# A change to a kernel

A Trainium2 kernel in raw Bass. Each change is traced through the code before it is run; then its result is given, and at the end why.

## The inputs

From the reference program:

~~~python
D_MODEL = 1024
BATCH = 1
SEQ = 512
DEPTH = 2
N_A = DEPTH // 2
N_B = DEPTH - N_A
POOL_WINDOWS = (2, 4, 8, 16)
POOL_GROUPS = len(POOL_WINDOWS)
GROUP_W = D_MODEL // POOL_GROUPS
MLA_HEADS = 8
QK_NOPE = 128
QK_ROPE = 64
V_HEAD = 128
Q_RANK = 768
KV_RANK = 256
ROPE_THETA = 10000.0
ATTN_SCALE = 1.0 / math.sqrt(QK_NOPE + QK_ROPE)
Q_BLOCK = 128
PEER_HEADS = 8
N_KEYS = 128
N_EXPERTS = N_KEYS * N_KEYS
PEER_TOPK = 16
PEER_DQ = 256
PEER_DHALF = PEER_DQ // 2
TOKEN_CHUNK = 128
PLE_DIM = 256
EPS = 1e-6
kernel_name = 'yoco_pool_mla_peer_ple_trunk'
_drawn_inputs = setup_inputs
def setup_inputs(seed: int = 0) -> dict:
    key = jax.random.key(seed)
    ks = jax.random.split(key, 24)
    f32 = jnp.float32
    def nrm(k, shape, fan_in):
        return jax.random.normal(k, shape, f32) * (fan_in ** -0.5)
    def gain(k, shape):
        return 1.0 + 0.02 * jax.random.normal(k, shape, f32)
    D = D_MODEL
    return {
        'x': jax.random.normal(ks[0], (BATCH, SEQ, D), f32),
        'p': jax.random.normal(ks[1], (DEPTH, BATCH, SEQ, PLE_DIM), f32),
        'positions': jax.random.randint(ks[2], (BATCH, 1), 0, 1024, jnp.int32) + jnp.arange(SEQ, dtype=jnp.int32)[None, :],
        'mix_norm': gain(ks[3], (DEPTH, D)),
        'ffn_norm': gain(ks[4], (DEPTH, D)),
        'pool_w': nrm(ks[5], (N_A, POOL_GROUPS, GROUP_W, GROUP_W), GROUP_W),
        'pool_scale': gain(ks[6], (N_A, D)),
        'kv_in_norm': gain(ks[7], (D,)),
        'w_dkv': nrm(ks[8], (D, KV_RANK + QK_ROPE), D),
        'kv_norm': gain(ks[9], (KV_RANK,)),
        'w_ukv': nrm(ks[10], (KV_RANK, MLA_HEADS * (QK_NOPE + V_HEAD)), KV_RANK),
        'w_dq': nrm(ks[11], (N_B, D, Q_RANK), D),
        'q_norm': gain(ks[12], (N_B, Q_RANK)),
        'w_uq': nrm(ks[13], (N_B, Q_RANK, MLA_HEADS * (QK_NOPE + QK_ROPE)), Q_RANK),
        'w_o': nrm(ks[14], (N_B, MLA_HEADS * V_HEAD, D), MLA_HEADS * V_HEAD),
        'peer_wq': nrm(ks[15], (DEPTH, D, PEER_HEADS * PEER_DQ), D),
        'peer_keys': nrm(ks[16], (DEPTH, PEER_HEADS, 2, N_KEYS, PEER_DHALF), PEER_DHALF),
        'peer_u': nrm(ks[17], (DEPTH, N_EXPERTS, D), D),
        'peer_v': nrm(ks[18], (DEPTH, N_EXPERTS, D), PEER_HEADS),
        'ple_norm': gain(ks[19], (DEPTH, D)),
        'ple_wg': nrm(ks[20], (DEPTH, D, D), D),
        'ple_wp': nrm(ks[21], (DEPTH, PLE_DIM, D), PLE_DIM),
        'final_norm': gain(ks[22], (D,)),
    }
def setup_inputs(seed=0):
    import zlib
    import numpy as np
    out = dict(_drawn_inputs(seed))
    spreads = {}
    factors = {'kv_in_norm': 8.0, 'kv_norm': 7.98, 'q_norm': 8.0, 'ple_norm': 7.437, 'final_norm': 2.819}
    for name, (base, spread) in spreads.items():
        noise = np.random.default_rng([zlib.crc32(name.encode()), seed]).standard_normal(out[name].shape)
        drawn = base * np.exp(spread * noise) if base else spread * noise
        out[name] = __import__('jax').numpy.asarray(drawn.astype(out[name].dtype))
    for name, factor in factors.items():
        out[name] = (out[name] * factor).astype(out[name].dtype)
    return out
~~~

## The kernel

This version passes the check below. Parts that the changes do not touch are left out, as marked.

~~~python
import numpy as np
import concourse.bass as bass
from concourse import mybir
from contextlib import ExitStack
F32 = mybir.dt.float32
BF16 = mybir.dt.bfloat16
I32 = mybir.dt.int32
U32 = mybir.dt.uint32
ALU = mybir.AluOpType
ACT = mybir.ActivationFunctionType
AX = mybir.AxisListType.X
P = 128
S, D, DEPTH = 512, 1024, 2
NC = S // P
DB = D // P
PAIRS = DEPTH * NC
WINDOWS = (2, 4, 8, 16)
GW = D // len(WINDOWS)
H, NOPE, ROPE, VH = 8, 128, 64, 128
HEAD_PAIRS = H // 2
HALF = ROPE // 2
QR, KVR = 768, 256
SCALE = 1.0 / float(np.sqrt(NOPE + ROPE))
PH, TOPK = 8, 16
KSEL = PH * TOPK
# ... lines 26 to 30 left out
PIECE = 2048
GROUP = 2
SLOTS = 8
# ... lines 34 to 36 left out
STEP = "step"
# ... lines 38 to 53 left out
C_WIDTH = C_EPS + 1
FULL_ROWS, SHORT = 4, 4
# ... lines 56 to 64 stand in the diff
    return stages_of(["enorm", "gates", "add"], g0, n)
def residual(g):
    return stages_of(["residual"], g, 1)
def ask_first(g0, n):
    return stages_of(["fnorm", "asks0"], g0, n) + rank(g0, 0)
def ask_second(g0, n):
    return stages_of(["asks1"], g0, n)
def keys_values(g0):
    return stages_of(["latent", "keys", "dq", "uq"], g0, 2)
# ... lines 74 to 82 stand in the diff
    residual(2) + attention(4) + ask_first(4, 2),
    residual(3) + ask_second(4, 2) + embed(2, 2) + keys_values(6),
    residual(4) + attention(6) + ask_first(6, 2),
    residual(5) + ask_second(6, 2) + embed(4, 2),
# ... lines 87 to 93 stand in the diff
    rank(4, 1) + rank(5, 0) + rank(5, 1),
    [],
# ... lines 96 to 98 left out
END = residual(7) + embed(7, 1)
SCHEDULE = START + [st for beside, step in zip(BESIDE, STEPS) for st in beside + step] + END
# ... lines 101 to 105 left out
PARTS = {
    "pool": lambda g, n: [3] + [6, 6] * n + [3],
    "fnorm": lambda g, n: [4] + [4] * n + [2],
    "trig": lambda g, n: [6, 0],
    "asks0": lambda g, n: [5 * n] + [6 * n] * 3 + [4 * n] * 2,
# ... lines 111 to 116 stand in the diff
    "add": lambda g, n: [5 * n, 4, 1, 1],
    "latent": lambda g, n: [2, 4, 5, 10, 4, 3, 2],
# ... lines 119 to 124 left out
}
def incs(stage, g0, n):
# ... lines 127 to 135 stand in the diff
        "uq": dict(m_copied=1, b_copied=1),
        "uqp": dict(m_copied=1, b_copied=1, t_filled=n, t_copied=n),
# ... lines 138 to 146 left out
def totals():
    count, at = {}, {}
    for st in SCHEDULE:
        at[st[:2]] = dict(count)
        for name, n in incs(*st).items():
            count[name] = count.get(name, 0) + n
# ... lines 153 to 160 stand in the diff
PIECES = {}
for _stage, _g, _n in SCHEDULE:
# ... lines 163 to 169 left out
def homes():
    found, ringed, first = [], [], {}
    for (name, g0, i), n in PIECES.items():
# ... lines 173 to 179 left out
        else:
            r = len(ringed)
            found.append(("ring", r % RING, r // RING, ringed[r - RING] if r >= RING else None, False))
# ... lines 183 to 197 stand in the diff
        placed[at].append(("beside", st, part))
    return placed
def run_between(stages, gather, close_pair=None):
    running, spread = {}, {"main": None, "beside": None}
    def step(lane):
        if spread[lane]:
            (stage, g0, n), part = spread[lane]
            ended = next(running[stage, g0, n], "ended")
            if ended != STEP:
                assert part < len(PARTS[stage](g0, n)) - 1 or ended == "ended", (stage, part)
                spread[lane] = None
# ... lines 209 to 211 left out
    def begin(lane, st, part):
        finish("main")
        if lane == "beside":
            finish("beside")
        stage, g0, n = st
        if stage in stages:
            if part == 0:
                running[st] = stages[stage](g0, n)
            spread[lane] = st, part
            step(lane)
    def run_all(sts):
        for st in sts:
# ... lines 224 to 230 stand in the diff
            for lane, st, part in parts:
                begin(lane, st, part)
# ... lines 233 to 241 left out
def trunk(nc, consts, pools, gcols, gains, positions, x, pT, uv, weights, keys, out):
    ctx = ExitStack()
    with ctx:
        def sb(name, shape, dt=F32):
            return ctx.enter_context(nc.sbuf_tensor(name, shape, dt))
        def sem(name):
            return ctx.enter_context(nc.semaphore(name))
        W2 = GROUP * P
        X = sb("X", [P, NC, D])
        KV = sb("KV", [P, 2 * NC * D])
# ... lines 252 to 260 stand in the diff
        gc = sb("gc", [P, G_WIDTH])
        gain = sb("gain", [P, D])
        HP = sb("HP", [P, HPB, D])
        A = sb("A", [P, 2, D])
        TT = sb("TT", [P, DB, W2])
        TU = sb("TU", [P, DB, W2])
        SC = sb("SC", [P, PIECE])
        SD = sb("SD", [P, PIECE])
# ... lines 269 to 273 left out
        rstd = sb("rstd", [P, TOTAL["normed"]])
# ... lines 275 to 286 left out
        best = sb("best", [P, PH, TOPK])
        pos_u = sb("pos_u", [P, PH, TOPK], U32)
        half_f = sb("half_f", [P, 2, KSEL])
        shifted = sb("shifted", [P, PH, TOPK])
# ... lines 291 to 293 left out
        nmax = sb("nmax", [P, NC * H])
        asum = sb("asum", [P, NC * H])
# ... lines 296 to 301 stand in the diff
        inv = cst[:, C_INV:C_INV + HALF]
        eps = cst[:, C_EPS:C_EPS + 1]
# ... lines 304 to 306 left out
        M = ps("M", D)
        T = ps("T", D)
# ... lines 309 to 314 stand in the diff
        ckvT = SD[:, 640:640 + 2 * W2].rearrange(blocks, b=2)
        qpe = [SD[:, 512 * i:512 * (i + 1)] for i in range(2)]
        rtmp = SD[:, 1536:2048]
        QT = TU
        QPT = A[0:ROPE, :, :].rearrange("p a (b t) -> p (a b) t", t=W2)
        keysT = TU[:, :, :].rearrange("p k (a t) -> p (k a) t", t=P)
        prob = SC[:, :].rearrange("p (k e s) -> p k e s", k=2, e=2)
        probT = SD[:, 0:D].rearrange("p (e s) -> p e s", e=2)
        adiag = SD[:, D:D + 2 * P].rearrange("p (e t) -> p e t", e=2)
# ... lines 324 to 330 stand in the diff
                    "slot": [sem(f"slot_loaded{i}") for i in range(SLOTS)]}
        keys_loaded = sem("keys_loaded")
        pt_loaded = sem("pt_loaded")
        gain_loaded = sem("gain_loaded")
        weights_used = sem("weights_used")
        normed = sem("normed")
        hat_ready, hp_ready, x_ready = sem("hat_ready"), sem("hp_ready"), sem("x_ready")
        t_filled = sem("t_filled")
        t_copied, m_copied, b_copied = sem("t_copied"), sem("m_copied"), sem("b_copied")
        squared, mixed, pooled = sem("squared"), sem("mixed"), sem("pooled")
# ... lines 341 to 343 left out
        gate_shifted, gate_exped = sem("gate_shifted"), sem("gate_exped")
        idx_ready, gate_ready = sem("idx_ready"), sem("gate_ready")
        rows_loaded = [sem(f"rows_loaded{i}") for i in range(SLOTS)]
        dotted, gelued, weighted, diag_ready = sem("dotted"), sem("gelued"), sem("weighted"), sem("diag_ready")
        pe_added, dve_added = sem("pe_added"), sem("dve_added")
        out_ready, out_stored = sem("out_ready"), sem("out_stored")
        dve_steps = sem("dve_steps")
        trig_shifted, trig_done = sem("trig_shifted"), sem("trig_done")
        copied = (m_copied, b_copied)
        def used(name, g0, i):
# ... lines 354 to 369 stand in the diff
                if name == "ple_wp":
                    width, c = size["add", g0] * P, g0 % NC
                    if groups:
                        sp.wait_ge(weights_used, last_wp)
                    sp.dma_start(pt[:, :, 0:width], pT[g0 // NC, :, :, c * P:c * P + width]).then_inc(pt_loaded, 16)
                    groups, last_wp = groups + 1, n + 1
                where, h, loads, had, there = HOMES[n]
                if where == "ring" and had is not None:
                    sp.wait_ge(weights_used, had + 1)
                if where == "KV" and not there and i == 0:
                    next_ffn = NC + 2 if name == "ple_wg" else g0
                    sp.wait_ge(x_ready, before("x_ready", "fnorm", next_ffn))
                if not there:
# ... lines 383 to 407 stand in the diff
                            pool.wait_ge(weights_used, s - FIRST_SLOT + 1)
                    elif on_dve(n - SLOTS):
                        pool.wait_ge(dve_added, adds_on_dve(n - SLOTS))
                    else:
                        pool.wait_ge(pe_added, adds_on_pe(n - SLOTS))
# ... lines 413 to 417 left out
        def _(pe):
# ... lines 419 to 422 left out
            def transposes(src, n, width=P, at=0):
                for b in range(n):
                    last = nc.tensor.transpose(T[0:width, at + b * P:at + (b + 1) * P],
                                               src[:, b * width:(b + 1) * width], ident)
                return last
# ... lines 428 to 432 left out
            def products(g0, n, name, pieces, lhsT, kb, cols, at=lambda i: i * 256):
                for i in pieces:
                    wp = piece(name, g0, i)
                    for ch in range(n):
                        if ch:
                            yield STEP
                        last = product(MB[ch][:, at(i):at(i) + cols], lhsT, ch, wp, kb, cols)
                    last.then_inc(weights_used, 1)
# ... lines 441 to 444 left out
            def pool_stage(g0, n):
                for i in range(n):
# ... lines 447 to 452 stand in the diff
                        wnd = b // 2
                        dst = T[:, b * P:(b + 1) * P]
# ... lines 455 to 457 left out
                        last = nc.tensor.matmul(dst, hpool[:, g % 2, b * P:(b + 1) * P],
                                                poolm[:, 1 if g else 0, wnd, :], start=(g == 0), stop=True)
                    last.then_inc(t_filled, 1)
                    yield
                    pe.wait_ge(t_copied, before("t_copied", "pool", g0) + i + 1)
                    if i:
                        pe.wait_ge(x_ready, before("x_ready", "pool", g0) + i)
                    else:
                        wait_mb("pool", g0, 1)
# ... lines 467 to 477 stand in the diff
                    pe.wait_ge(t_copied, before("t_copied", "fnorm", g0) + i)
                    transposes(HP[:, (g0 + i) % HPB, :], DB).then_inc(t_filled, 1)
            def asks_stage(half, g0, n):
                stage, width = f"asks{half}", n * P
                def queries(p):
                    dst, name = ((B, "b_copied"), (M, "m_copied"))[p % 2]
# ... lines 484 to 669 left out
            def gather(n):
# ... lines 671 to 674 left out
                if n == mine[0] and g:
                    pe.wait_ge(x_ready, before("x_ready", "residual", g - 1) + 1)
                s = k % SLOTS
                pe.wait_ge(diag_ready, adds_on_pe(n))
                for half in range(2):
                    last = nc.tensor.matmul(acc[:, half * 512:half * 512 + 512],
                                            diag[adds_on_pe(n) % DIAGS][:],
                                            slot[s][:, D + half * 512:D + half * 512 + 512],
# ... lines 683 to 689 stand in the diff
            def norm(stage, g0, src, width, i=0):
# ... lines 691 to 694 left out
                nc.scalar.activation(rms[:, n:n + 1], ss[:, n:n + 1], ACT.Sqrt, bias=eps, scale=1.0 / width
# ... lines 696 to 715 stand in the diff
                    nc.scalar.activation(TT[:, :, i * P:(i + 1) * P], T[:, :].rearrange(blocks, t=P), ACT.Copy
                                         ).then_inc(t_copied, 1)
            def asks_stage(half, g0, n):
                stage = f"asks{half}"
                for p in range(4):
                    yield
                    act.wait_ge(weights_used, used("wq", g0, 4 * half + p))
                    if p >= 2:
                        act.wait_ge(t_filled, before("t_filled", stage, g0) + p - 1)
                    nc.scalar.activation(asked[:, p % 2, :, 0:n * P],
                                         (B, M)[p % 2][:, :].rearrange("p (e t) -> p e t", e=2)[:, :, 0:n * P],
                                         ACT.Copy).then_inc((b_copied, m_copied)[p % 2], 1)
            def trig_stage(g, n):
# ... lines 729 to 740 stand in the diff
                    norm("latent", g0, X[:, (g0 + i) % NC, :], D, i)
# ... lines 742 to 820 left out
            def add_stage(g0, n):
                yield
                yield
                if g0 >= NC:
                    for i in range(n):
                        act.wait_ge(x_ready, before("x_ready", "add", g0) + i + 1)
                        norm("add", g0, X[:, (g0 + i) % NC, :], D, i)
                    yield
                    for i in range(n):
                        c = (g0 + i) % NC
                        act.wait_ge(out_ready, c + 1)
# ... lines 832 to 845 stand in the diff
                nc.scalar.activation(w[:, s:s + 1], act_a[:, s:s + 1], ACT.Copy, scale=gate[:, g % HPB, k:k + 1]
                                     ).then_inc(weighted, 1)
                if not on_dve(n):
                    act.wait_ge(weighted, n + 1)
# ... lines 850 to 855 stand in the diff
        @block.vector
        def _(dve):
            steps = [0]
            def step(ins):
                ins.then_inc(dve_steps, 1)
                steps[0] += 1
            def settle():
                dve.wait_ge(dve_steps, steps[0])
            def reciprocal_rms(stage, g0, i=0):
                n = norm_number(stage, g0, i)
                dve.wait_ge(normed, n + 1)
# ... lines 867 to 869 left out
            def columns(at, n):
                return gc[:, at:at + n].unsqueeze(2).broadcast_to([P, n, P])
            def pool_stage(g0, n):
                def mix(i):
                    g = g0 + i
# ... lines 875 to 890 stand in the diff
                mix(0)
                for i in range(n):
                    yield
# ... lines 894 to 910 stand in the diff
                step(nc.vector.max(tops[:, 0:8], values))
                settle()
                step(nc.vector.match_replace(left, tops[:, 0:8], values, LOW))
                step(nc.vector.max_index(places[:, 0:8], tops[:, 0:8], values))
                settle()
                step(nc.vector.max(tops[:, 8:16], left))
                settle()
                return nc.vector.max_index(places[:, 8:16], tops[:, 8:16], left)
            def asks_stage(half, g0, n):
                stage = f"asks{half}"
                yield
                for p in range(4):
                    yield
                    dve.wait_ge(t_filled, before("t_filled", stage, g0) + p + 1)
                    j = p % 2
                    for r in range(2 * n):
# ... lines 927 to 929 left out
                        if r < 2 * n - 1:
# ... lines 931 to 941 stand in the diff
                    place[:, :].unsqueeze(1).broadcast_to([P, 2 * nh, TOPK]), ALU.bitwise_or))
                cand = SC[:, 0:nh * CANDS].rearrange("p (h c) -> p h c", h=nh)
                left = SC[:, D:D + nh * CANDS].rearrange("p (h c) -> p h c", h=nh)
                for rows, cols, at in ((slice(0, FULL_ROWS), TOPK, slice(0, FULL)),
                                       (slice(FULL_ROWS, TOPK), SHORT, slice(FULL, CANDS))):
                    count = rows.stop - rows.start
                    step(nc.vector.tensor_tensor(
                        cand[:, :, at].rearrange("p h (i j) -> p h i j", j=cols),
                        top[:, i, hs, 0, rows].unsqueeze(3).broadcast_to([P, nh, count, cols]),
# ... lines 951 to 995 stand in the diff
                step(nc.vector.reduce_sum(gsum[:, hs], shifted[:, hs, :], axis=AX))
# ... lines 997 to 999 left out
                nc.vector.tensor_tensor(gate[:, g % HPB, ks].rearrange("p (h k) -> p h k", h=nh), shifted[:, hs, :],
# ... lines 1001 to 1006 stand in the diff
                magic = float(np.float32(1.5 * 2 ** 23))
# ... lines 1008 to 1166 left out
            def add_stage(g0, n):
                yield
                dve.wait_ge(weights_used, used("ple_wp", g0, 0))
                for i in range(n):
                    name = ("m_copied", "b_copied")[i]
                    dve.wait_ge(copied[i], before(name, "add", g0))
                    nc.vector.tensor_tensor(A[:, i, :], A[:, i, :], MB[i][:, :], ALU.mult).then_inc(copied[i], 1)
                    yield STEP
                for i in range(n):
                    c, name = (g0 + i) % NC, ("m_copied", "b_copied")[i]
                    dve.wait_ge(copied[i], before(name, "add", g0) + 1)
                    nc.vector.tensor_tensor(X[:, c, :], X[:, c, :], A[:, i, :], ALU.add).then_inc(x_ready, 1)
                    if i < n - 1:
                        yield STEP
                if g0 >= NC:
# ... lines 1182 to 1188 stand in the diff
                        nc.vector.scalar_tensor_tensor(outs[c], X[:, c, :], r, gain[:, :], ALU.mult, ALU.mult
# ... lines 1190 to 1196 stand in the diff
            def add_late():
                while late:
# ... lines 1199 to 1203 left out
                    nc.vector.scalar_tensor_tensor(Xc, slot[s][:, D:2 * D], w[:, s:s + 1], Xc,
                                                   ALU.mult, ALU.add).then_inc(dve_added, 1)
            def gather(n):
# ... lines 1207 to 1209 left out
                nc.vector.tensor_tensor_reduce(
                    out=slot[s][:, 0:D], in0=slot[s][:, 0:D], in1=HP[:, g % HPB, :], scale=1.0, scalar=0.0,
                    op0=ALU.mult, op1=ALU.add, accum_out=a[:, s:s + 1]).then_inc(dotted, 1)
# ... lines 1213 to 1215 left out
            def close_pair(g):
                add_late()
# ... lines 1218 to 1224 stand in the diff
    c = np.zeros((P, C_WIDTH), np.float32)
    c[:, C_IDENT:C_IDENT + P] = np.eye(P)
# ... lines 1227 to 1230 left out
    pools = np.zeros((P, 3, len(WINDOWS), P), np.float32)
# ... lines 1232 to 1243 left out
def kernel(x, p, positions, mix_norm, ffn_norm, pool_w, pool_scale, kv_in_norm, w_dkv, kv_norm, w_ukv,
# ... lines 1245 to 1248 left out
     w_o, peer_wq, peer_keys, peer_u, peer_v, ple_norm, ple_wg, ple_wp, final_norm) = (
        np.asarray(v) for v in (
            x, p, positions, mix_norm, ffn_norm, pool_w, pool_scale, kv_in_norm, w_dkv, kv_norm, w_ukv, w_dq, q_norm,
            w_uq, w_o, peer_wq, peer_keys, peer_u, peer_v, ple_norm, ple_wg, ple_wp, final_norm))
    consts, pools = shape_constants()
    arrays = {
# ... lines 1255 to 1262 stand in the diff
    }
    for l in range(DEPTH):
# ... lines 1265 to 1296 left out
~~~

## The check

Each version is built for the chip and then run in the instruction-level simulator with its race detector on. The run must end, and the outputs must be finite and agree with the reference within bounds. A version can fail by a data race, a semaphore race, a deadlock, NaN or inf, wrong values, a read of memory that it has not written, or a refusal by the build. The simulator fills memory that was never written with NaN and refuses most reads of bytes that still belong to an earlier tile.

## Change 1, to the kernel above

~~~diff
--- before.py
+++ after.py
@@ -56,9 +56,15 @@
 FULL = FULL_ROWS * TOPK
 CANDS = FULL + (TOPK - FULL_ROWS) * SHORT
 G_KV, G_MIX1, G_PLE, G_CKV, G_Q = 0, DB, 2 * DB, 4 * DB, 4 * DB + KVR // P
-G_WIDTH = G_Q + QR // P
+G_MIX0 = G_Q + QR // P
+G_FFN0 = G_MIX0 + DB
+G_WIDTH = G_FFN0 + DB
 def stages_of(names, g0, n):
     return [(name, g0, n) for name in names]
+RANKS = {"rank0": (0, 4), "rank1": (4, 4), "rank_a": (0, 1), "rank_b": (1, 1), "rank_c": (2, 2)}
+def ranks_of(g):
+    names = ("rank_a", "rank_b", "rank_c", "rank1") if g == 0 else ("rank0", "rank1")
+    return {RANKS[name][0] * TOPK: name for name in names}
 def rank(g, half):
     return stages_of([f"rank{half}"], g, 1)
 def embed(g0, n):
@@ -74,9 +80,9 @@
 def attention(g0):
     return (stages_of(["uqp"], g0, 2) + stages_of(["heads"], g0, 1) + stages_of(["heads"], g0 + 1, 1) +
             stages_of(["wo"], g0, 2))
-START = stages_of(["pool"], 0, 1) + ask_first(0, 1)
+START = stages_of(["pool", "fnorm", "asks0", "rank_a"], 0, 1)
 STEPS = [
-    (ask_second(0, 1) + stages_of(["pool"], 1, 1) + stages_of(["pool"], 2, 2) + ask_first(1, 1) +
+    (ask_second(0, 1) + stages_of(["pool"], 1, 3) + ask_first(1, 1) +
      stages_of(["trig"], 0, 1)),
     residual(0) + ask_second(1, 1) + ask_first(2, 2),
     residual(1) + ask_second(2, 2) + embed(0, 2) + keys_values(4),
@@ -87,7 +93,7 @@
     residual(6) + embed(6, 1),
 ]
 BESIDE = [
-    rank(0, 1),
+    stages_of(["rank_b", "rank_c"], 0, 1) + rank(0, 1),
     rank(1, 1),
     rank(2, 1) + rank(3, 0) + rank(3, 1),
     [],
@@ -111,6 +117,9 @@
     "asks1": lambda g, n: [5 * n] + [6 * n] * 3 + [3 * n] * 2,
     "rank0": lambda g, n: [10, 10],
     "rank1": lambda g, n: [10, 10],
+    "rank_a": lambda g, n: [3, 3],
+    "rank_b": lambda g, n: [3, 3],
+    "rank_c": lambda g, n: [5, 5],
     "residual": lambda g, n: [2, 0],
     "enorm": lambda g, n: [4] + [4] * n + [2],
     "gates": lambda g, n: [5 * n] * 4 + [2],
@@ -127,9 +136,8 @@
     second = 1 if n == 2 else 0
     return {
         "pool": dict(normed=n, t_filled=n, t_copied=n, x_ready=n, pooled=n - 1),
-        "fnorm": dict(normed=n, hp_ready=n, t_filled=n, t_copied=n),
-        "rank0": dict(idx_ready=1),
-        "rank1": dict(idx_ready=1),
+        "fnorm": dict(normed=n, hp_ready=n, t_filled=n if g0 else 2, t_copied=n if g0 else 2),
+        **{name: dict(idx_ready=1) for name in RANKS},
         "latent": dict(normed=2 * n, hat_ready=n, t_filled=n + 1, t_copied=n + 1, m_copied=1, b_copied=1),
         "keys": dict(m_copied=2, b_copied=2),
         "dq": dict(normed=n, m_copied=1, b_copied=1, t_filled=n, t_copied=n),
@@ -153,8 +161,8 @@
     return at, count
 AT, TOTAL = totals()
 EMBED_GROUPS = [g0 for s, g0, n in SCHEDULE if s == "enorm"]
-KEY_GROUPS = [g0 for i, (s, g0, n) in enumerate(SCHEDULE) if s == "asks0" and any(
-    t in ("pool", "latent") for t, _, _ in SCHEDULE[max([0] + [j for j in range(i) if SCHEDULE[j][0] == "asks0"]):i])]
+KEY_GROUPS = [g0 for i, (s, g0, n) in enumerate(SCHEDULE) if s == "asks0" and (g0 == 0 or any(
+    t == "latent" for t, _, _ in SCHEDULE[max([0] + [j for j in range(i) if SCHEDULE[j][0] == "asks0"]):i]))]
 PLACE = {g0 + i: i for s, g0, n in SCHEDULE if s == "fnorm" for i in range(n)}
 def before(name, stage, g0):
     return AT[stage, g0].get(name, 0)
@@ -183,15 +191,24 @@
             ringed.append(n)
     return found
 HOMES = homes()
+STARTED = 3
+START_PARTS = [(st, part) for st in START
+               for part in range(STARTED if st[0] == "asks0" else len(PARTS[st[0]](*st[1:])))]
+LATER = [(0, "main", "asks0", 3), (2, "beside", "rank_b", 0), (3, "beside", "rank_b", 1), (5, "main", "asks0", 4),
+         (8, "main", "asks0", 5), (10, "beside", "rank_c", 0), (13, "beside", "rank_c", 1)]
 def placed_parts(g):
     placed, done = [[] for _ in range(KSEL)], 0
     begin, last = DVE_HEAD - 1, KSEL - 18
+    if g == 0:
+        begin = LATER[-1][0]
+        for at, lane, name, part in LATER:
+            placed[at].append((lane, (name, 0, 1), part))
     total = max(PACE * last, sum(sum(PARTS[st[0]](*st[1:])) for st in STEPS[g]))
     for st in STEPS[g]:
         for part, share in enumerate(PARTS[st[0]](*st[1:])):
             placed[begin + int(done * (last - begin) / total)].append(("main", st, part))
             done += share
-    beside = [(st, part) for st in BESIDE[g] for part in range(len(PARTS[st[0]](*st[1:])))]
+    beside = [(st, part) for st in BESIDE[g] if st[0] not in ("rank_b", "rank_c") for part in range(len(PARTS[st[0]](*st[1:])))]
     for i, (st, part) in enumerate(beside):
         first = 2 + max(u for u in range(KSEL) if any(s[0] == "asks1" for _, s, _ in placed[u]))
         at = first + 8 * i if i < 2 else first + 18 + (i - 2) * (last - 10 - first - 18) // 3
@@ -224,7 +241,8 @@
             for part in range(len(PARTS[st[0]](*st[1:]))):
                 begin("main", st, part)
         finish("main")
-    run_all(START)
+    for st, part in START_PARTS:
+        begin("main", st, part)
     for g in range(PAIRS):
         for k, parts in enumerate(placed_parts(g)):
             began = [lane for lane, _, _ in parts]
@@ -252,9 +270,8 @@
         KT = KV[:, 0:NC * D].rearrange("p (h s) -> p h s", h=H)
         V = KV[:, NC * D:2 * NC * D].rearrange("p (c d) -> p c d", c=NC)
         poolm = KV[:, 0:12 * P].rearrange("p (k w t) -> p k w t", k=3, w=4)
-        mix_gain = KV[:, 12 * P:12 * P + D]
-        pool_scale = KV[:, 12 * P + D:12 * P + 2 * D]
-        hpool = KV[:, 12 * P + 2 * D:12 * P + 4 * D].rearrange("p (i d) -> p i d", i=2)
+        pool_scale = KV[:, 12 * P:12 * P + D]
+        hpool = KV[:, 12 * P + D:12 * P + 3 * D].rearrange("p (i d) -> p i d", i=2)
         KPE = sb("KPE", [ROPE, S])
         cs = sb("cs", [P, 2, NC, HALF])
         cst = sb("cst", [P, C_WIDTH])
@@ -296,6 +313,7 @@
         arec = sb("arec", [P, NC * H])
         pos_i = sb("pos_i", [P, NC], I32)
         pos_f = sb("pos_f", [P, NC])
+        rooted = sb("rooted", [P, 1])
         ident = cst[:, C_IDENT:C_IDENT + P]
         mask = cst[:, C_MASK:C_MASK + P]
         iota = cst[:, C_IOTA:C_IOTA + TOPK]
@@ -309,6 +327,7 @@
         B = ps("B", D)
         MB = (M, B)
         blocks = "p (b t) -> p b t"
+        TP = TT[:, :, P:2 * P]
         asked = A[:, :, :].rearrange("p a (q t) -> p a q t", q=4)[:, :, 0:2, :]
         ckv = [SD[:, 320 * i:320 * i + KVR] for i in range(2)]
         kpe = [SD[:, 320 * i + KVR:320 * (i + 1)] for i in range(2)]
@@ -324,7 +343,9 @@
         wanted = half_f[:, :, KSEL // 2:KSEL].bitcast(U32)
         apart = SC[:, :].bitcast(U32)
         outs = [TU[:, 4 * i:4 * i + 4, :].rearrange("p b t -> p (b t)") for i in range(2)] + [SD[:, 0:D], SD[:, D:2 * D]]
-        cst_loaded, const_loaded, late_loaded = sem("cst_loaded"), sem("const_loaded"), sem("late_loaded")
+        cst_loaded, cols_loaded, scale_loaded = sem("cst_loaded"), sem("cols_loaded"), sem("scale_loaded")
+        pools_loaded, positions_loaded, one_ready = sem("pools_loaded"), sem("positions_loaded"), sem("one_ready")
+        half_pooled, half_ready = sem("half_pooled"), sem("half_ready")
         x_loaded = [sem(f"x_loaded{c}") for c in range(NC)]
         w_loaded = {"ring": [sem(f"ring_loaded{i}") for i in range(RING)],
                     "KV": [sem(f"kept_loaded{i}") for i in range(4)],
@@ -354,16 +375,13 @@
             return PIECES[name, g0, i] + 1
         def norm_number(stage, g0, i=0):
             return before("normed", stage, g0) + i
-        CONSTS, LATE = 2, 4
         block = ctx.enter_context(nc.Block())
         @block.sync
         def _(sp):
             sp.dma_start(X[:, 0, :], x[0:P, :]).then_inc(x_loaded[0], 16)
             sp.dma_start(cst[:], consts).then_inc(cst_loaded, 16)
-            sp.dma_start(mix_gain, gains[0:1, :].broadcast_to([P, D])).then_inc(const_loaded, 16)
-            sp.dma_start(KV[:, 0:12 * P], pools).then_inc(const_loaded, 16)
-            late_constants = ((pool_scale, gains[1:2, :].broadcast_to([P, D])), (gain[:], gains[2:3, :].broadcast_to([P, D])),
-                              (gc[:], gcols), (pos_i[:], positions))
+            sp.dma_start(KV[:, 0:4 * P], pools[:, 0:4 * P]).then_inc(pools_loaded, 16)
+            sp.dma_start(gc[:], gcols).then_inc(cols_loaded, 16)
             groups = 0
             for (name, g0, i), n in PIECES.items():
                 size = {st[:2]: st[2] for st in SCHEDULE}
@@ -383,25 +401,29 @@
                     src = weights[name, g0 // NC][i]
                     sp.dma_start(places[where][h][:, 0:src.shape[1]], src).then_inc(w_loaded[where][h], 16)
                 if n == 0:
-                    for dst, values in late_constants:
-                        sp.dma_start(dst, values).then_inc(late_loaded, 16)
-                if name == "wq" and i == 1 and g0 in KEY_GROUPS:
-                    sp.wait_ge(x_ready, before("x_ready", "fnorm", g0))
+                    sp.dma_start(pool_scale, gains[0:1, :].broadcast_to([P, D])).then_inc(scale_loaded, 16)
+                if name == "wq" and i == (1 if g0 else 0) and g0 in KEY_GROUPS:
+                    if g0:
+                        sp.wait_ge(x_ready, before("x_ready", "fnorm", g0))
                     sp.dma_start(TU[:, :, :], keys[g0 // NC]).then_inc(keys_loaded, 16)
+                    if g0 == 0:
+                        sp.dma_start(gain[:], gains[1:2, :].broadcast_to([P, D])).then_inc(gain_loaded, 16)
                 if n == FIRST_PIECES - 1:
+                    sp.dma_start(KV[:, 4 * P:12 * P], pools[:, 4 * P:12 * P]).then_inc(pools_loaded, 16)
+                    sp.dma_start(pos_i[:], positions).then_inc(positions_loaded, 16)
                     for c in range(1, NC):
                         sp.dma_start(X[:, c, :], x[c * P:(c + 1) * P, :]).then_inc(x_loaded[c], 16)
                 if (name, i) == ("wq", 7) and g0 in (NC - 2, PAIRS - 2):
                     sp.wait_ge(hp_ready, g0 + 2)
-                    sp.dma_start(gain[:], gains[3 + g0 // NC:4 + g0 // NC, :].broadcast_to([P, D])
+                    sp.dma_start(gain[:], gains[2 + g0 // NC:3 + g0 // NC, :].broadcast_to([P, D])
                                  ).then_inc(gain_loaded, 16)
         @block.gpsimd
         def _(pool):
+            nc.gpsimd.memset(rooted[:], 1.0).then_inc(one_ready, 1)
             for g in range(PAIRS):
                 for k in range(KSEL):
-                    if k % (KSEL // 2) == 0:
-                        half = k // (KSEL // 2)
-                        pool.wait_ge(idx_ready, before("idx_ready", f"rank{half}", g) + 1)
+                    if k in ranks_of(g):
+                        pool.wait_ge(idx_ready, before("idx_ready", ranks_of(g)[k], g) + 1)
                     n, s = g * KSEL + k, k % SLOTS
                     if n < SLOTS:
                         if s >= FIRST_SLOT:
@@ -447,6 +469,7 @@
                     yield
                     g = g0 + i
                     pe.wait_ge(mixed, g + 1)
+                    pe.wait_ge(pools_loaded, 32 if g else 16)
                     if g:
                         pe.wait_ge(t_copied, before("t_copied", "pool", g0) + i)
                     for b in range(DB):
@@ -467,11 +490,20 @@
                         wp = piece("pool_w", g0, 0)
                     for wnd in range(len(WINDOWS)):
                         for k in range(2):
-                            last = nc.tensor.matmul(M[:, wnd * GW:(wnd + 1) * GW], TU[:, 2 * wnd + k, 0:P],
+                            last = nc.tensor.matmul(M[:, wnd * GW:(wnd + 1) * GW], TP[:, 2 * wnd + k, :],
                                                     wp[:, (2 * wnd + k) * GW:(2 * wnd + k + 1) * GW],
                                                     start=(k == 0), stop=(k == 1))
+                        if g == 0 and wnd == 1:
+                            last.then_inc(half_pooled, 1)
                     last.then_inc(pooled if i < n - 1 else weights_used, 1)
             def fnorm_stage(g0, n):
+                if g0 == 0:
+                    yield
+                    pe.wait_ge(t_copied, before("t_copied", "fnorm", 0))
+                    for half in range(2):
+                        pe.wait_ge((half_ready, x_ready)[half], 1)
+                        transposes(X[:, 0, half * 512:half * 512 + 512], 4, at=half * 512).then_inc(t_filled, 1)
+                    return
                 for i in range(n):
                     yield
                     pe.wait_ge(hp_ready, g0 + i + 1)
@@ -683,7 +715,6 @@
                                             start=(n == mine[0]), stop=(n == mine[-1]))
                 last.then_inc(pe_added, 1)
             pe.wait_ge(cst_loaded, 16)
-            pe.wait_ge(const_loaded, 16 * CONSTS)
             run_between(stages, gather)
         @block.scalar
         def _(act):
@@ -696,20 +727,18 @@
                                      ).then_inc(normed, 1)
             def pool_stage(g0, n):
                 for i in range(n):
+                    if i:
+                        yield STEP
                     act.wait_ge(x_loaded[g0 + i], 16)
                     norm("pool", g0, X[:, g0 + i, :], D, i)
-                for i in range(n):
-                    yield
-                    yield
-                    act.wait_ge(t_filled, before("t_filled", "pool", g0) + i + 1)
-                    if i:
-                        act.wait_ge(pooled, before("pooled", "pool", g0) + i)
-                    nc.scalar.activation(TU[:, :, 0:P], T[:, :].rearrange(blocks, t=P), ACT.Copy).then_inc(t_copied, 1)
+                yield
             def fnorm_stage(g0, n):
                 act.wait_ge(x_ready, before("x_ready", "fnorm", g0))
                 for i in range(n):
                     norm("fnorm", g0, X[:, (g0 + i) % NC, :], D, i)
                 yield
+                if g0 == 0:
+                    return
                 for i in range(n):
                     yield
                     act.wait_ge(t_filled, before("t_filled", "fnorm", g0) + i + 1)
@@ -729,12 +758,18 @@
                 yield
                 act.wait_ge(trig_shifted, 1)
                 nc.scalar.activation(cs[:, :, :, :], cs[:, :, :, :], ACT.Sin).then_inc(trig_done, 1)
-            def rank_stage(half, g, n):
-                yield
-                turn = before("idx_ready", f"rank{half}", g) + 1
-                act.wait_ge(gate_shifted, turn)
-                hs = slice(4 * half, 4 * half + 4)
-                nc.scalar.activation(shifted[:, hs, :], shifted[:, hs, :], ACT.Exp).then_inc(gate_exped, 1)
+            def rank_stage(name, g, n):
+                yield
+                h0, nh = RANKS[name]
+                act.wait_ge(gate_shifted, before("idx_ready", name, g) + 1)
+                hs = slice(h0, h0 + nh)
+                if g == 0:
+                    r = norm_number("fnorm", 0)
+                    act.wait_ge(hp_ready, 1)
+                    nc.scalar.activation(shifted[:, hs, :], shifted[:, hs, :], ACT.Exp, scale=rstd[:, r:r + 1]
+                                         ).then_inc(gate_exped, 1)
+                else:
+                    nc.scalar.activation(shifted[:, hs, :], shifted[:, hs, :], ACT.Exp).then_inc(gate_exped, 1)
             def latent_stage(g0, n):
                 act.wait_ge(x_ready, before("x_ready", "latent", g0))
                 for i in range(n):
@@ -832,14 +867,16 @@
                         act.dma_start(out[c * P:(c + 1) * P, :], outs[c]).then_inc(out_stored, 16)
             stages = dict(pool=pool_stage, fnorm=fnorm_stage, asks0=lambda g, n: asks_stage(0, g, n),
                           asks1=lambda g, n: asks_stage(1, g, n), trig=trig_stage,
-                          rank0=lambda g, n: rank_stage(0, g, n), rank1=lambda g, n: rank_stage(1, g, n),
+                          rank0=lambda g, n: rank_stage("rank0", g, n), rank1=lambda g, n: rank_stage("rank1", g, n),
+                          rank_a=lambda g, n: rank_stage("rank_a", g, n), rank_b=lambda g, n: rank_stage("rank_b", g, n),
+                          rank_c=lambda g, n: rank_stage("rank_c", g, n),
                           latent=latent_stage, keys=keys_stage, dq=dq_stage, uq=uq_stage, uqp=uqp_stage,
                           heads=heads_stage, enorm=enorm_stage, gates=gates_stage, add=add_stage)
             def gather(n):
                 g, k = divmod(n, KSEL)
-                s, half = k % SLOTS, k // (KSEL // 2)
-                if k % (KSEL // 2) == 0:
-                    act.wait_ge(gate_ready, before("idx_ready", f"rank{half}", g) + 1)
+                s = k % SLOTS
+                if k in ranks_of(g):
+                    act.wait_ge(gate_ready, before("idx_ready", ranks_of(g)[k], g) + 1)
                 act.wait_ge(dotted, n + 1)
                 nc.scalar.activation(act_a[:, s:s + 1], a[:, s:s + 1], ACT.Gelu_apprx_tanh).then_inc(gelued, 1)
                 act.wait_ge(gelued, n + 1)
@@ -850,6 +887,8 @@
                     if adds_on_pe(n) > DIAGS:
                         act.wait_ge(pe_added, adds_on_pe(n) - DIAGS)
                     nc.scalar.activation(diag[adds_on_pe(n) % DIAGS][:], ident, ACT.Copy, scale=w[:, s:s + 1]).then_inc(diag_ready, 1)
+            act.wait_ge(one_ready, 1)
+            nc.scalar.activation(rooted[:], rooted[:], ACT.Sqrt)
             act.wait_ge(cst_loaded, 16)
             run_between(stages, gather)
             act.wait_ge(out_stored, 16 * NC)
@@ -875,16 +914,33 @@
                     r = reciprocal_rms("pool", g0, i)
                     if g >= 2:
                         dve.wait_ge(t_filled, before("t_filled", "pool", g0) + i)
-                    nc.vector.scalar_tensor_tensor(hpool[:, g % 2, :], X[:, g, :], r, mix_gain, ALU.mult, ALU.mult
-                                                   ).then_inc(mixed, 1)
-                def add(i):
-                    g = g0 + i
-                    if g == 0:
-                        dve.wait_ge(late_loaded, 16 * LATE)
+                    nc.vector.tensor_scalar(hpool[:, g % 2, :], X[:, g, :], r, None, ALU.mult).then_inc(mixed, 1)
+                def turned(i):
+                    if g0 + i == 0:
+                        dve.wait_ge(cols_loaded, 16)
+                    dve.wait_ge(t_filled, before("t_filled", "pool", g0) + i + 1)
+                    nc.vector.tensor_tensor(TP, T[:, :].rearrange(blocks, t=P), columns(G_MIX0, DB), ALU.mult
+                                            ).then_inc(t_copied, 1)
+                def product_done(i):
                     if i < n - 1:
                         dve.wait_ge(pooled, before("pooled", "pool", g0) + i + 1)
                     else:
                         dve.wait_ge(weights_used, used("pool_w", g0, 0))
+                def add_first():
+                    dve.wait_ge(scale_loaded, 16)
+                    for half in range(2):
+                        at = slice(half * 512, half * 512 + 512)
+                        if half:
+                            product_done(0)
+                        else:
+                            dve.wait_ge(half_pooled, 1)
+                        step(nc.vector.tensor_tensor(SD[:, at], M[:, at], pool_scale[:, at], ALU.mult))
+                        settle()
+                        nc.vector.tensor_tensor(X[:, 0, at], X[:, 0, at], SD[:, at], ALU.add
+                                                ).then_inc((half_ready, x_ready)[half], 1)
+                def add(i):
+                    g = g0 + i
+                    product_done(i)
                     step(nc.vector.tensor_tensor(SD[:, 0:D], M[:, :], pool_scale, ALU.mult))
                     settle()
                     nc.vector.tensor_tensor(X[:, g, :], X[:, g, :], SD[:, 0:D], ALU.add).then_inc(x_ready, 1)
@@ -894,17 +950,28 @@
                     if i:
                         add(i - 1)
                     yield
+                    turned(i)
                     if i < n - 1:
                         mix(i + 1)
                 yield
-                add(n - 1)
+                if g0:
+                    add(n - 1)
+                else:
+                    add_first()
             def fnorm_stage(g0, n):
                 yield
+                if g0 == 0:
+                    for half in range(2):
+                        dve.wait_ge(t_filled, before("t_filled", "fnorm", 0) + half + 1)
+                        nc.vector.tensor_tensor(TT[:, 4 * half:4 * half + 4, 0:P],
+                                                T[:, half * 512:half * 512 + 512].rearrange(blocks, t=P),
+                                                columns(G_FFN0 + 4 * half, 4), ALU.mult).then_inc(t_copied, 1)
+                    dve.wait_ge(gain_loaded, 16)
                 for i in range(n):
                     g = g0 + i
                     r = reciprocal_rms("fnorm", g0, i)
                     if g == NC:
-                        dve.wait_ge(gain_loaded, 16)
+                        dve.wait_ge(gain_loaded, 32)
                     nc.vector.scalar_tensor_tensor(HP[:, g % HPB, :], X[:, g % NC, :], r, gain[:, :], ALU.mult, ALU.mult
                                                    ).then_inc(hp_ready, 1)
             def top16(values, left, tops, places):
@@ -931,11 +998,12 @@
                             step(found)
                             yield STEP
                     found.then_inc(t_copied, 1)
-            def rank_stage(half, g, n):
-                i, hs, nh = PLACE[g], slice(4 * half, 4 * half + 4), 4
-                asks = f"asks{half}", g - i
-                turn = before("idx_ready", f"rank{half}", g) + 1
-                dve.wait_ge(t_copied, before("t_copied", *asks) + 4)
+            def rank_stage(name, g, n):
+                h0, nh = RANKS[name]
+                i, hs, nk = PLACE[g], slice(h0, h0 + nh), nh * TOPK
+                asks = f"asks{h0 // 4}", g - i
+                turn = before("idx_ready", name, g) + 1
+                dve.wait_ge(t_copied, before("t_copied", *asks) + h0 % 4 + nh)
                 step(nc.vector.tensor_tensor(
                     keyed[:, hs, :, :].rearrange("p h e j -> p (h e) j"),
                     top_u[:, i, hs, :, :].rearrange("p h e j -> p (h e) j"),
@@ -951,45 +1019,48 @@
                         top[:, i, hs, 1, 0:cols].unsqueeze(2).broadcast_to([P, nh, count, cols]), ALU.add))
                 settle()
                 for h in range(nh):
-                    yield STEP
+                    if nh > 1:
+                        yield STEP
                     settle()
-                    step(top16(cand[:, h, :], left[:, h, :], best[:, 4 * half + h, :], pos_u[:, 4 * half + h, :]))
+                    step(top16(cand[:, h, :], left[:, h, :], best[:, h0 + h, :], pos_u[:, h0 + h, :]))
                 settle()
                 nc.vector.tensor_tensor(shifted[:, hs, :], best[:, hs, :], best[:, hs, 0:1].broadcast_to([P, nh, TOPK]),
                                         ALU.subtract).then_inc(gate_shifted, 1)
                 yield
-                nk = nh * TOPK
                 flat = pos_u[:, hs, :].rearrange("p h k -> p (h k)")
-                step(nc.vector.tensor_scalar(wanted[:, 0, :], flat, 2, None, ALU.logical_shift_right))
-                settle()
-                step(nc.vector.tensor_scalar(half_f[:, 0, 0:nk], wanted[:, 0, :], float(FULL // 4), 0.0,
+                step(nc.vector.tensor_scalar(wanted[:, 0, 0:nk], flat, 2, None, ALU.logical_shift_right))
+                settle()
+                step(nc.vector.tensor_scalar(half_f[:, 0, 0:nk], wanted[:, 0, 0:nk], float(FULL // 4), 0.0,
                                              ALU.subtract, ALU.max))
                 settle()
                 step(nc.vector.scalar_tensor_tensor(flat, half_f[:, 0, 0:nk], float(TOPK - SHORT), flat,
                                                     ALU.mult, ALU.add))
                 settle()
-                step(nc.vector.tensor_scalar(wanted[:, 0, :], flat, TOPK * (TOPK - 1), 3, ALU.bitwise_and,
+                step(nc.vector.tensor_scalar(wanted[:, 0, 0:nk], flat, TOPK * (TOPK - 1), 3, ALU.bitwise_and,
                                              ALU.logical_shift_left))
-                step(nc.vector.tensor_scalar(wanted[:, 1, :], flat, TOPK - 1, 7, ALU.bitwise_and,
+                step(nc.vector.tensor_scalar(wanted[:, 1, 0:nk], flat, TOPK - 1, 7, ALU.bitwise_and,
                                              ALU.logical_shift_left))
                 settle()
                 for p in range(2):
-                    yield STEP
-                    v = apart[:, p * D:(p + 1) * D]
+                    if nh > 1 or p:
+                        yield STEP
+                    v = apart[:, p * D:p * D + nk * TOPK]
                     step(nc.vector.tensor_tensor(
                         v.rearrange("p (h k j) -> p h k j", h=nh, k=TOPK),
                         keyed[:, hs, p, :].unsqueeze(2).broadcast_to([P, nh, TOPK, TOPK]),
-                        wanted[:, p, :].rearrange("p (h k) -> p h k", h=nh).unsqueeze(3)
+                        wanted[:, p, 0:nk].rearrange("p (h k) -> p h k", h=nh).unsqueeze(3)
                         .broadcast_to([P, nh, TOPK, TOPK]), ALU.bitwise_xor))
-                    yield STEP
+                    if nh > 1:
+                        yield STEP
                     settle()
                     q = p
                     step(nc.vector.tensor_reduce(half_f[:, q, 0:nk],
-                                                 apart[:, q * D:(q + 1) * D].rearrange("p (n j) -> p n j", j=TOPK),
+                                                 apart[:, q * D:q * D + nk * TOPK].rearrange("p (n j) -> p n j", j=TOPK),
                                                  AX, ALU.min))
-                yield STEP
-                settle()
-                ks = slice(half * nk, (half + 1) * nk)
+                if nh > 1:
+                    yield STEP
+                settle()
+                ks = slice(h0 * TOPK, h0 * TOPK + nk)
                 nc.vector.scalar_tensor_tensor(idx[:, g % HPB, ks], half_f[:, 0, 0:nk], float(P), half_f[:, 1, 0:nk],
                                                ALU.mult, ALU.add).then_inc(idx_ready, 1)
                 dve.wait_ge(gate_exped, turn)
@@ -1001,6 +1072,7 @@
                                         grec[:, hs].unsqueeze(2).broadcast_to([P, nh, TOPK]), ALU.mult
                                         ).then_inc(gate_ready, 1)
             def trig_stage(g, n):
+                dve.wait_ge(positions_loaded, 16)
                 step(nc.vector.tensor_copy(pos_f[:], pos_i[:]))
                 settle()
                 angle, turns = SC[:, 0:NC * HALF], SC[:, 512:512 + NC * HALF]
@@ -1182,7 +1254,7 @@
                     yield
                     yield
                     if g0 == NC:
-                        dve.wait_ge(gain_loaded, 32)
+                        dve.wait_ge(gain_loaded, 48)
                     for i in range(n):
                         c = (g0 + i) % NC
                         r = reciprocal_rms("add", g0, i)
@@ -1190,7 +1262,9 @@
                                                        ).then_inc(out_ready, 1)
             stages = dict(pool=pool_stage, fnorm=fnorm_stage, asks0=lambda g, n: asks_stage(0, g, n),
                           asks1=lambda g, n: asks_stage(1, g, n), trig=trig_stage,
-                          rank0=lambda g, n: rank_stage(0, g, n), rank1=lambda g, n: rank_stage(1, g, n),
+                          rank0=lambda g, n: rank_stage("rank0", g, n), rank1=lambda g, n: rank_stage("rank1", g, n),
+                          rank_a=lambda g, n: rank_stage("rank_a", g, n), rank_b=lambda g, n: rank_stage("rank_b", g, n),
+                          rank_c=lambda g, n: rank_stage("rank_c", g, n),
                           latent=latent_stage, dq=dq_stage, uqp=uqp_stage, heads=heads_stage, wo=wo_stage,
                           residual=residual_stage, enorm=enorm_stage, add=add_stage)
             late = []
@@ -1218,7 +1292,6 @@
             dve.wait_ge(cst_loaded, 16)
             step(nc.vector.tensor_scalar(place[:], iota, float(P), None, ALU.mult))
             settle()
-            dve.wait_ge(const_loaded, 16 * CONSTS)
             run_between(stages, gather, close_pair)
 def shape_constants():
     t = np.arange(P)
@@ -1255,8 +1328,8 @@
         "consts": consts,
         "pools": pools,
         "gcols": np.concatenate([v.reshape(-1, P).T for v in (kv_in_norm, mix_norm[1], ple_norm[0], ple_norm[1],
-                                                              kv_norm, q_norm[0])], axis=1),
-        "gains": np.stack([mix_norm[0], pool_scale[0], ffn_norm[0], ffn_norm[1], final_norm]),
+                                                              kv_norm, q_norm[0], mix_norm[0], ffn_norm[0])], axis=1),
+        "gains": np.stack([pool_scale[0], ffn_norm[0], ffn_norm[1], final_norm]),
         "positions": positions.reshape(NC, P).T,
         "x": x.reshape(S, D),
         "pT": p.reshape(DEPTH, S, PLE // P, P).transpose(0, 3, 2, 1),
~~~

### Trace

1. Hunks in order.
- Constants: G_MIX0 and G_FFN0 widen `gc` to 56 columns. RANKS and ranks_of split rank0 of g=0 into rank_a, rank_b, rank_c.
- Schedule: START is pool, fnorm, asks0, rank_a; pool(1,3) is merged; BESIDE[0] changes; PARTS gains three entries.
- incs: fnorm(0) counts 2 on t_filled and t_copied. KEY_GROUPS is redefined.
- placed_parts: START_PARTS and LATER.
- KV layout: `mix_gain` removed, pool_scale and hpool moved. New `rooted` and `TP`. Semaphores cols, scale, pools, positions, one, half_pooled, half_ready replace const and late.
- SP: pools in two DMAs on pools_loaded; keys and gain requested at wq 0.
- GPSIMD: memset, idx waits by ranks_of.
- PE: pools wait, TP operand, fnorm(0) transposes X in halves.
- ACT: pool copies moved to DVE, Exp with rstd scale, early Sqrt.
- DVE: turned, add_first, fnorm(0), rank_stage.
- - Host: `mix_norm[0]` and `ffn_norm[0]` appended to gcols, `mix_norm[0]` dropped from gains.

2. Columns. G_CKV = 32 and G_Q = 34, so G_MIX0 = 40, G_FFN0 = 48, width 56. The host concatenates 8+8+8+8+2+6+8+8 = 56 in that order. The gains rows are 0 pool_scale, 1 ffn0, 2 ffn1, 3 final. The DMAs use row 1, then `2 + g0 // NC` for g0 = 2 and 6, which gives 2 and 3. These agree.

3. Arithmetic. Does moving mix_norm past the pooling change values? Pooling mixes tokens; the gain is per feature. After pooling, T holds features on partitions, and `columns(G_MIX0, DB)` multiplies by feature. In fnorm(0), transposed raw X times ffn0 lacks the rstd factor, so scores are scaled by a positive row factor. The top-k order is kept and Exp takes `scale=rstd[:, r:r + 1]`. The g == 0 branch also covers rank1, which uses the same TT. Values hold.

4. rstd availability. ACT waits `hp_ready` 1; DVE issues reciprocal_rms before the HP write. DVE waits normed, which ACT gives in fnorm after x_ready 1. No cycle is visible there.

5. Partial asks0. On DVE, part 0 ends at the first yield, part 1 at the p=0 yield, and part 2 does p=0. START_PARTS runs parts 0 to 2, then rank_a, which waits `before + 0 + 1`: head 0 is done. Part 3 at k=0 does head 1, then rank_b at k=2 waits +2. Parts 4 and 5 at k=5 and k=8 do heads 2 and 3, then rank_c at k=10 waits 2+2 = 4. idx_ready order is a, b, c, rank1, as in SCHEDULE. Pool asks at k = 0, 16, 32, 64, and rank_c's last part begins at k=13. It closes.

6. Rank slices. rank_a has nk = 16, so `wanted[:, 0, 0:nk]`, `half_f[:, 0, 0:nk]` and `apart[:, p * D:p * D + 256]` match. For nh = 4, nk * TOPK = 1024 = D, the old extent. ks is 0:16, 16:32, 32:64, 64:128.

7. TP and TU. The pool stage used TU[:, :, 0:P], so keys had to be reloaded. Now TP is TT columns 128 to 255 and asks1(0) reads columns 0 to 127, so pool(1,3) does not meet it. keysT stays valid until latent, and KEY_GROUPS becomes 0, 4, 6. Removing the x_ready wait for g0 = 0 is safe for TU, since the pool no longer touches it. TP rewriting: `add(i - 1)` waits pooled before `turned(i)`, so PE has read TP.

8. hpool. mix(i+1) follows turned(i), which waits t_filled +i+1. For g=3, slot 1 was last read by g=2 and t_filled +2 covers it. Closed by that wait.

9. Halves. T, M and B are 1024 fp32, two banks each. half_pooled fires after wnd 1 (M columns 0 to 511); DVE reads that bank while PE writes the other. fnorm(0) transposes 4 blocks per bank, and DVE waits +1 and +2. ACT reads all of X[:,0] after x_ready, which the second half's add raises. The first half's add raises only half_ready. The Trainium skill gives VectorE a strict FIFO queue and a start gap between operations, yet it warns that this gap does not make results visible. A small doubt remains about a cross-engine read after a later instruction's increment.

10. New operands. `rooted` is written by GPSIMD memset and awaited through one_ready before the Sqrt. Each DVE tensor_tensor has one PSUM input. gc is awaited by cols_loaded at turned(0), pool_scale by scale_loaded, pos_i by positions_loaded.

11. gain_loaded. Wait 16 precedes the first HP write; the second gain DMA waits hp_ready 4, so 16 and 32 belong to distinct DMAs. The third waits hp_ready 8. These are ordered.

12. pools_loaded. SP issues `KV[:, 0:4 * P]` with +16, then, at `n == FIRST_PIECES - 1`, `KV[:, 4 * P:12 * P]` with +16 on the same semaphore. PE waits `pools_loaded, 32 if g else 16`. Does anything hold the second DMA until PE has passed the wait for 16?
- Pieces start with pool_w (n=0), wq 0 (n=1), wq 1 (n=2).
- The printed waits in the loop are: the ple_wp wait, not an early piece; `where == "ring" and had is not None`, false for a ring's first use; the KV wait, for kept pieces; and the wq key wait, now under `if g0:` and so skipped for g0 = 0.
- The old const_loaded was waited only at its full 32, where arrival order did not matter.
So no printed wait separates the second DMA from PE's wait. FIRST_PIECES and the homes of the first pieces are left out, but GPSIMD's `weights_used, s - FIRST_SLOT + 1` fits first pieces going straight into row slots.

13. Consequence. The Trainium skill (DMA: Bandwidth & Descriptors) says completion is not FIFO per issuing engine, and that two in-flight DMAs sharing one semaphore can meet an intermediate wait with the later DMA's increments. Fifteen engines of the first and one of the second make 16. PE could then multiply with `poolm[:, 0, ...]` partly unlanded. In a timed run the first 256 KiB probably lands first, so values may be right; the fault is in the ordering, which a race detector inspects. The other loads (x_loaded per chunk, one semaphore per slot) avoid this sharing.

14. Weighing. Arithmetic, placements and buffer moves close. The half-0 add under x_ready is a lesser doubt. The intermediate wait on pools_loaded with two unordered DMAs comes first, at the first pool matmul, whatever the data. The forecast is a semaphore race, with the reservation that hidden first-piece homes might add a wait or that same-queue DMAs are taken as ordered.

Verdict before the run: it fails with a semaphore race (chance of passing: 33 in 100).

### Result

The version failed with a semaphore race.

~~~text
SemaphoreRace: PE (I-4365) waits for semaphore $103 pools_loaded >= 16, which can be met by SP (I-54) (incremented it to 16) and also by SP (I-64) (incremented it to 32): on hardware the wait may pass after either.
~~~

## Trying a fix

Steps 12 and 13 found this fault. The wait is PE's `pools_loaded, 32 if g else 16` at g = 0; I-54 is the `0:4 * P` load, I-64 the `4 * P:12 * P` load. A repair can keep the second load's increments off that count; its own semaphore does so without delaying SP.

~~~diff
--- before.py
+++ after.py
@@ -347,4 +347,5 @@
         pools_loaded, positions_loaded, one_ready = sem("pools_loaded"), sem("positions_loaded"), sem("one_ready")
         half_pooled, half_ready = sem("half_pooled"), sem("half_ready")
+        more_pools_loaded = sem("more_pools_loaded")
         x_loaded = [sem(f"x_loaded{c}") for c in range(NC)]
         w_loaded = {"ring": [sem(f"ring_loaded{i}") for i in range(RING)],
@@ -410,5 +411,5 @@
                         sp.dma_start(gain[:], gains[1:2, :].broadcast_to([P, D])).then_inc(gain_loaded, 16)
                 if n == FIRST_PIECES - 1:
-                    sp.dma_start(KV[:, 4 * P:12 * P], pools[:, 4 * P:12 * P]).then_inc(pools_loaded, 16)
+                    sp.dma_start(KV[:, 4 * P:12 * P], pools[:, 4 * P:12 * P]).then_inc(more_pools_loaded, 16)
                     sp.dma_start(pos_i[:], positions).then_inc(positions_loaded, 16)
                     for c in range(1, NC):
@@ -470,5 +471,7 @@
                     g = g0 + i
                     pe.wait_ge(mixed, g + 1)
-                    pe.wait_ge(pools_loaded, 32 if g else 16)
+                    pe.wait_ge(pools_loaded, 16)
+                    if g:
+                        pe.wait_ge(more_pools_loaded, 16)
                     if g:
                         pe.wait_ge(t_copied, before("t_copied", "pool", g0) + i)
~~~

Each pool semaphore now gets one DMA and is waited only at 16, so neither wait can be met by the other load. Group 0 reads only `poolm[:, 0]` in the printed matmul; later groups wait for both loads. One more semaphore should fit. The gain loads are held apart by hp_ready. The main risk is a second fault in the many new hand-overs, such as the halves of X, TP or the split ranks, hidden behind this early stop. Chance of passing: 66 in 100.

The patched version passed the check.

The pass confirms that giving the second pool load its own semaphore closes the reported race and that no second fault stood behind it in the check; the version was not run on a chip. This cures the fault. Groups above 0 already waited for both loads, and the early start of group 0 is kept. The wait on `pools_loaded` for those groups is redundant but harmless.

## Why change 1 failed

An intermediate count on a semaphore shared by two DMAs in flight proves neither load complete. The message shows the two increments that can meet the wait, and the Trainium skill (DMA: Bandwidth & Descriptors) gives the same rule. Before the change `const_loaded` was also shared, but PE and DVE waited only for its full 32, which needs both loads.

On a chip the pool matmul for g = 0 could read part of `poolm` before it landed; that page reports such stale reads on trn2 in one test program. How often it would happen here is not run.

The trace in hindsight. Steps 12 and 13 decided it. Recounts hold: 40, 48 and 56 columns; fifteen plus one is 16; `KV[:, 0:4 * P]` is 256 KiB.

Step 12's list of the loop's printed waits leaves out `sp.wait_ge(hp_ready, g0 + 2)`, which runs only for g0 of 2 and 6 and so does not touch the pair. Step 12 rested partly on left-out lines, FIRST_PIECES and the homes of the first pieces; the message settles that no wait there orders the pair. Step 10's sentence that each DVE `tensor_tensor` has one PSUM input is false as written: the adds of `SD` into `X` read only SBUF, and the rule asks for at most one PSUM input. Step 13's remark that the load "probably lands first" was a guess and is not run. Step 9's doubt about the first half's add concerns lines that are unchanged in the patched version, which passed; this settles nothing about the chip.

To carry over. When a change splits one load into two on the same semaphore and adds a wait for the first one's count, check that the second load's increments are ordered after that wait, or after the first load's full count has arrived. Otherwise give each load its own semaphore, or wait for the total of both.
